# A change to a kernel

A Trainium2 kernel in Tile. Each change is traced through the code before it is run; then its result is given, and at the end why.

## The inputs

From the reference program:

~~~python
D_MODEL = 1024
BATCH = 1
SEQ = 1024
DEPTH = 1
CHUNK = 64
D_MIX = D_MODEL
GLA_W = D_MIX // 2
GLA_HEADS = 4
GLA_DV = GLA_W // GLA_HEADS
GLA_DK = GLA_DV // 2
GLA_QK_W = GLA_HEADS * GLA_DK
GLA_GATE_RANK = 16
GLA_GATE_TAU = 16.0
HGRN_W = D_MIX // 4
HGRN_HEADS = 4
HGRN_DV = HGRN_W // HGRN_HEADS
HGRN_DK = 64
HGRN_QK_W = HGRN_HEADS * HGRN_DK
SB_W = D_MIX - GLA_W - HGRN_W
SB_HEADS = 4
SB_DH = SB_W // SB_HEADS
SB_BLOCK = 128
IN_WIDTHS = (GLA_QK_W, GLA_QK_W, GLA_W, GLA_GATE_RANK, GLA_W,
             HGRN_QK_W, HGRN_QK_W, HGRN_W, HGRN_W,
             SB_W, SB_W, SB_W, SB_W)
D_IN = sum(IN_WIDTHS)
EPS = 1e-6
ATT_HEADS = 8
ATT_KV_HEADS = 2
ATT_HEAD_DIM = 64
ATT_GROUP = ATT_HEADS // ATT_KV_HEADS
WINDOW = 128
BLOCK = 128
ML_HEADS = 4
ML_HEAD_DIM = 128
ML_CHUNK = 64
CONV_WIDTH = 4
MEM_LEN = 256
X_HEADS = 4
X_HEAD_DIM = 128
N_GROUPS = 4
EXPERTS_PER_GROUP = 8
N_EXPERTS = N_GROUPS * EXPERTS_PER_GROUP
TOP_K = 2
D_EXPERT = 512
MOE_BLOCK = 128
def setup_inputs(seed=0):
    out = dict(first_inputs(seed))
    for name, value in second_inputs(seed + 1).items():
        if name != "x":
            out[name + "_2"] = value
    return out
def setup_inputs(seed=0):
    import zlib
    import numpy as np
    out = dict(_drawn_inputs(seed))
    spreads = {}
    factors = {'b_gla_gate': 3.055,
     'conv_b_2': 7.19,
     'norm_att_out_2': 3.36,
     'norm_ml_out_2': 3.345,
     'norm_cross_2': 8.0,
     'norm_mem_2': 8.0,
     'b_router_group_2': 30.904,
     'b_router_expert_2': 40.912,
     'norm_final_2': 7.913,
     'norm_ffn_2': 8.0}
    for name, (base, spread) in spreads.items():
        noise = np.random.default_rng([zlib.crc32(name.encode()), seed]).standard_normal(out[name].shape)
        drawn = base * np.exp(spread * noise) if base else spread * noise
        out[name] = __import__('jax').numpy.asarray(drawn.astype(out[name].dtype))
    for name, factor in factors.items():
        out[name] = (out[name] * factor).astype(out[name].dtype)
    return out
~~~

## The kernel

This version passes the check below. Parts that the changes do not touch are left out, as marked.

~~~python
import math
from contextlib import ExitStack
import concourse.bass as bass
import concourse.tile as tile
from concourse import mybir
from concourse._compat import with_exitstack
from concourse.masks import make_identity
F32 = mybir.dt.float32
F32R = mybir.dt.float32r
I32 = mybir.dt.int32
U8 = mybir.dt.uint8
BF16 = mybir.dt.bfloat16
AF = mybir.ActivationFunctionType
ALU = mybir.AluOpType
AX = mybir.AxisListType
PSUM = bass.MemoryType.PSUM
EPS = 1e-6
S = 1024
D = 1024
HALF = 512
LEVELS = (64, 32, 16, 8, 4, 2)
@with_exitstack
# ... lines 23 to 29 left out
):
    nc = tc.nc
    pe, act, dve, pool, sp = nc.tensor, nc.scalar, nc.vector, nc.gpsimd, nc.sync
    def A(o, i, f, **kw):
        act.activation(out=o, in_=i, func=f, **kw)
    def TT(o, a, b, op, eng=None):
        (eng or dve).tensor_tensor(out=o, in0=a, in1=b, op=op)
    def TS(o, a, s1, op0, s2=None, op1=None, eng=None):
        if op1 is None:
            (eng or dve).tensor_scalar(out=o, in0=a, scalar1=s1, scalar2=None, op0=op0)
        else:
            (eng or dve).tensor_scalar(out=o, in0=a, scalar1=s1, scalar2=s2, op0=op0, op1=op1)
    def STT(o, a, s, b, op0, op1, **kw):
        dve.scalar_tensor_tensor(out=o, in0=a, scalar=s, in1=b, op0=op0, op1=op1, **kw)
    def show(name, ap, view=lambda d: d):
        if dbg is not None and name in dbg:
            sp.dma_start(out=view(dbg[name]), in_=ap)
    MUL, ADD, SUB, MAX, MIN, POW, DIV = (
        ALU.mult, ALU.add, ALU.subtract, ALU.max, ALU.min, ALU.pow, ALU.divide)
    act.preload_act_table_set("natural_log_exp_and_others")
    def mkpool(name, stack=None, bufs=1, **kw):
        return (stack or ctx).enter_context(tc.tile_pool(name=name, bufs=bufs, reuse_waits="tile", **kw))
    const = mkpool("const")
    ps_stack = ExitStack()
    ps = [mkpool("ps", ps_stack, space=PSUM)]
    def bank(tag, bufs):
        return ps[0].tile([128, 512], F32, name=tag, tag=tag, bufs=bufs)
    def mmb():
        return bank("mm", 2)
    def tpb():
        return bank("tp", 2)
    def atb():
        return bank("tp", 2)
    def atb2():
        return ps[0].tile([128, 2, 512], F32, name="at2", tag="at2", bufs=2)
    ident = const.tile([128, 128], F32, name="ident")
    make_identity(nc, ident)
    cols = const.tile([128, 128], F32, name="cols")
    ncol = [0]
    def col(n):
        a = cols[:, ncol[0]:ncol[0] + n]
        ncol[0] += n
        return a
    def vec_cols(v, n):
        a = col(n)
        sp.dma_start(out=a, in_=v.rearrange("(k p) -> p k", p=128))
        return a
    st = mkpool("st")
    front = ExitStack()
    wp = mkpool("wp", front)
    big = mkpool("big", front)
    nx = mkpool("nx", front)
    def split(hi, lo, src, scale=None):
        if scale is None:
            A(hi, src, AF.Copy)
            TT(lo, src, hi.bitcast(F32), SUB)
        else:
            A(hi, src, AF.Identity, scale=scale)
            STT(lo, src, scale, hi.bitcast(F32), MUL, SUB)
    def slab(parts, k, n):
        raw = wp.tile([128, 1024], F32, name="raw", tag="raw", bufs=2)
        rv = raw[:, 0:k * n].rearrange("p (k n) -> p k n", k=k)
        o = 0
        for part in parts:
            w = part.shape[-1]
            sp.dma_start(out=rv[:, :, o:o + w], in_=part)
            o += w
        hi = wp.tile([128, 1024], F32R, name="whi", tag="whi", bufs=2)
        lo = wp.tile([128, 1024], F32R, name="wlo", tag="wlo", bufs=2)
        with tc.high_priority():
            split(hi[:, 0:k * n], lo[:, 0:k * n], raw[:, 0:k * n])
        return (hi[:, 0:k * n].rearrange("p (k n) -> p k n", k=k),
                lo[:, 0:k * n].rearrange("p (k n) -> p k n", k=k))
    def kview(w):
        return w.rearrange("(k p) n -> p k n", p=128)
    def mm3(o, l, r, start, stop):
        pe.matmul(out=o, lhsT=l[0], rhs=r[0], start=start, stop=False)
        pe.matmul(out=o, lhsT=l[0], rhs=r[1], start=False, stop=False)
        pe.matmul(out=o, lhsT=l[1], rhs=r[0], start=False, stop=stop)
    def fslice(n=HALF):
        t = big.tile([128, 2, HALF], F32R, name="fs", tag="fs", bufs=NB)
        return t[:, 0, 0:n], t[:, 1, 0:n]
    NB = 13
    def proj_fm(hT, parts, n=128, k=8):
        w = slab(parts, k, n)
        o = mmb()
        for i in range(k):
            mm3(o[0:n, 0:hT[i][0].shape[-1]], (w[0][:, i], w[1][:, i]), hT[i], i == 0, i == k - 1)
        return o
    def proj_tm(hT, w, c0, done, kk=8, n=256):
        nt = hT[0][0].shape[-1] // 128
        step = 4
        ws = [slab([kview(w)[:, k0:k0 + step, c0:c0 + n]], step, n) for k0 in range(0, kk, step)]
        for j in range(nt // 2):
# ... lines 124 to 130 left out
            done(j, o)
    def transpose4(o, srcs):
        for j, s in enumerate(srcs):
            pe.transpose(o[0:s.shape[-1], j * 128:j * 128 + s.shape[0]], s, ident[0:s.shape[0], 0:s.shape[0]])
    ones = const.tile([128, 1], F32, name="ones")
    pool.memset(ones, 1.0)
    mhalf = const.tile([128, 8], F32, name="mhalf")
    pool.memset(mhalf, -0.5)
    def rsq(o, ms, n):
        TS(o, ms, EPS, ADD, eng=pool)
        TT(o, o, mhalf[0:o.shape[0], 0:n], POW, eng=pool)
    def rstd_of(xt, n, junk):
        ss = st.tile([128, 1], F32, name="ss", tag="ss", bufs=4)
        A(junk, xt, AF.Square, scale=float(n) ** -0.5, accum_out=ss)
        r = st.tile([128, 1], F32, name="rstd", tag="rstd", bufs=4)
        rsq(r, ss, 1)
        return r
    def feat(srcs, scale=None, bias=None, n=HALF, kk=8):
        out_ = []
        for k in range(kk):
            o = tpb()
            transpose4(o, [s[:, k * 128:(k + 1) * 128] for s in srcs])
            src = o[:, 0:n]
            hi, lo = fslice(n)
            if bias is not None:
                t = st.tile([128, 512], F32, name="ft", tag="ft", bufs=2)
                TS(t[:, 0:n], src, scale[:, k:k + 1], MUL, bias[:, k:k + 1], ADD)
                split(hi, lo, t[:, 0:n])
            else:
                split(hi, lo, src, None if scale is None else scale[:, k:k + 1])
            out_.append((hi, lo))
        return out_
    def rows_of(h, t, n=1):
        return slice(h * HALF + t * 128, h * HALF + (t + n) * 128)
    def load_rows(src, h, n=4, tag="xt", bufs=4, p=None):
        xr = []
        for t in range(n):
            xt = (p or nx).tile([128, D], F32, name=tag, tag=tag, bufs=bufs)
            sp.dma_start(out=xt, in_=src[rows_of(h, t), :])
            xr.append(xt)
        return xr
    rms = const.tile([128, 2, 8], F32, name="rms")
    def resid_out(h, yT, w, kk, src, dst, kind, mul=None, pre=None):
        sq = st.tile([128, 4, 4], F32, name="sqs", tag="sqs", bufs=2)
        for n in range(4):
            cs_ = slice(n * 256, (n + 1) * 256)
            def done(j, b, n=n, cs_=cs_):
                xp = nx.tile([128, 2, 256], F32, name="xp", tag="xp", bufs=3)
                rs = rows_of(h, 2 * j, 2)
                sp.dma_start(out=xp, in_=src[rs, cs_].rearrange("(a p) n -> p a n", p=128))
                if pre is not None:
                    pre(xp, 2 * j, cs_)
                if mul is not None:
                    tmp = st.tile([128, 2, 256], F32, name="ot", tag="ft", bufs=2)
                    TT(tmp, b, mul[:, None, cs_].to_broadcast([128, 2, 256]), MUL)
                    TT(xp, xp, tmp, ADD)
                else:
                    TT(xp, b, xp, ADD)
                for a in range(2):
                    A(junk_tile()[:, 0:256], xp[:, a], AF.Square, scale=float(D) ** -0.5,
                      accum_out=sq[:, 2 * j + a, n:n + 1])
                pool.dma_start(out=dst[rs, cs_].rearrange("(a p) n -> p a n", p=128), in_=xp)
            proj_tm(yT, w, n * 256, done, kk=kk)
        r = rms[:, kind, 4 * h:4 * h + 4]
        dve.reduce_sum(out=r, in_=sq, axis=AX.X)
        rsq(r, r, 4)
    def junk_tile():
        return st.tile([128, 1024], BF16, name="junk", tag="junk", bufs=1)
    u_d = tc.dram_tile([S, D], F32)
    b1_stack = ExitStack()
    b1 = mkpool("b1", b1_stack)
    resetm = b1.tile([128, HALF], F32, name="resetm")
    pool.memset(resetm, 1.0)
    pool.memset(resetm[:, ::128], 0.0)
    lmask = b1.tile([128, 6, 256], U8, name="lmask")
    dmask = b1.tile([128, 128], U8, name="dmask")
    with tc.tile_pool(name="mk", bufs=1) as mk:
        si = mk.tile([128, 1], I32, name="si")
        ti = mk.tile([128, 256], I32, name="ti")
        s2 = mk.tile([128, 1], I32, name="s2")
        t2 = mk.tile([128, 256], I32, name="t2")
        sf = mk.tile([128, 2], F32, name="sf")
        tf = mk.tile([128, 256], F32, name="tf")
        pool.iota(si, pattern=[[0, 1]], base=0, channel_multiplier=1)
        pool.iota(ti, pattern=[[0, 4], [1, 64]], base=0, channel_multiplier=0)
        for l, sh in enumerate((5, 4, 3, 2, 1, 0)):
            TS(s2, si, sh, ALU.arith_shift_right)
            TS(t2, ti, sh, ALU.arith_shift_right, 1, ALU.arith_shift_left)
            dve.tensor_copy(out=sf[:, 0:1], in_=s2)
            dve.tensor_copy(out=tf, in_=t2)
            TS(lmask[:, l], tf, sf[:, 0:1], ALU.is_equal)
        dve.tensor_copy(out=dmask, in_=ident)
    cc = vec_cols(c[0], 8)
    cs = col(8)
    TS(cs, cc, -1.0, MUL, 40.0, MIN)
    A(cs, cs, AF.Exp)
    A(cs, cs, AF.Ln, bias=1.0)
    A(cs, cs, AF.Exp, scale=-1.0)
    TT(cs, cc, cs, MUL)
    bsh = vec_cols(b_ada[0, 0:1024], 8)
    bsc = vec_cols(b_ada[0, 1024:2048], 8)
    gcol = vec_cols(b_ada[0, 2048:3072], 8)
    shc, scc = col(8), col(8)
    gate = b1.tile([128, D], F32, name="gate")
    def ada_cols(c0, n):
        o = mmb()
        for k in range(8):
            for c1 in range(0, n, 8):
                raw = adp.tile([128, 1024], F32, name="wa", tag="wa", bufs=16)
                sp.dma_start(out=raw, in_=w_ada[0, k * 128:(k + 1) * 128, (c0 + c1) * 128:(c0 + c1 + 8) * 128])
                for j in range(8):
                    pe.matmul(out=o[:, c1 + j:c1 + j + 1], lhsT=raw[:, j * 128:(j + 1) * 128], rhs=cs[:, k:k + 1],
                              start=(k == 0 and c1 + j == 0), stop=(k == 7 and c1 + j == n - 1))
        return o
    wl_raw = b1.tile([128, 8, 16], F32, name="wl_raw")
    sp.dma_start(out=wl_raw, in_=kview(w_in[0])[:, :, 1024:1040])
    wl = b1.tile([128, 8, 32], F32R, name="wl")
    A(wl[:, :, 0:16], wl_raw, AF.Copy)
    TT(wl[:, :, 16:32], wl_raw, wl[:, :, 0:16].bitcast(F32), SUB)
    w2 = b1.tile([32, 256], F32, name="w2")
    sp.dma_start(out=w2[0:16], in_=w_gla_gate2[0])
    sp.dma_start(out=w2[16:32], in_=w_gla_gate2[0])
# ... lines 253 to 257 left out
    sp.dma_start(out=hnw[0:64], in_=hgrn_norm_w[0].rearrange("(p o) -> p o", o=1))
    sp.dma_start(out=hnw[64:128], in_=hgrn_norm_w[0].rearrange("(p o) -> p o", o=1))
# ... lines 260 to 270 left out
    def ada_gate():
        o = ada_cols(16, 8)
        TT(gcol, o[:, 0:8], gcol, ADD)
        for g in range(2):
            o = tpb()
            for j in range(4):
                dg = st.tile([128, 128], F32, name="dg", tag="ft", bufs=2)
                TS(dg, ident, gcol[:, 4 * g + j:4 * g + j + 1], MUL)
                pe.matmul(out=o[:, j * 128:(j + 1) * 128], lhsT=ones.to_broadcast([128, 128]), rhs=dg, start=True,
                          stop=True)
            dve.tensor_copy(out=gate[:, g * 512:(g + 1) * 512], in_=o)
    def h_first(h, xt):
        for x_ in xt:
            r = rstd_of(x_, D, junk_tile())
            TS(x_, x_, r, MUL)
        return feat(xt, scc, shc)
    x0 = load_rows(x[0], 0)
    ad_stack = ExitStack()
    adp = mkpool("adp", ad_stack)
    ap_ = ada_cols(0, 16)
    TT(shc, ap_[:, 0:8], bsh, ADD)
    STT(scc, ap_[:, 8:16], 1.0, bsc, ADD, ADD)
    hT0 = h_first(0, x0)
    ada_gate()
    ad_stack.close()
    a1_stack = ExitStack()
    a1 = mkpool("a1", a1_stack)
    stf = [a1.tile([128, 2, 4, 128], F32, name=f"stf{i}") for i in range(1)]
    for t in stf:
        pool.memset(t, 0.0)
    kc_full = a1.tile([128, 2, S], F32, name="kc_full")
    vc_full = a1.tile([128, 8, 256], F32, name="vc_full")
    states = {}
    n_pair = [0]
    def gla_pair(key, h, q, k, sp_, v, dv, cexp, write):
        full = stf[n_pair[0] % len(stf)]
        n_pair[0] += 1
        P = a1.tile([128, HALF], F32, name="P", tag="P", bufs=2)
        dve.tensor_tensor_scan(out=P, data0=resetm, data1=sp_, initial=0.0, op0=MUL, op1=ADD)
        P3 = P.rearrange("p (c t) -> p c t", t=128)
        for l, B in enumerate(LEVELS + (1,)):
            if l % 2 == 0:
                lp = atb2()
            lv = lp[:, :, 256 * (l % 2):256 * (l % 2) + 256]
            nb = HALF // (2 * B)
            qp = a1.tile([128, HALF // 2], F32, name="qp", tag="qp", bufs=2)
# ... lines 317 to 319 left out
            if B > 1:
                d = a1.tile([128, HALF], F32, name="d", tag="d", bufs=3)
# ... lines 322 to 324 left out
                E = a1.tile([128, HALF], F32, name="E", tag="E", bufs=3)
# ... lines 326 to 329 left out
                kp = a1.tile([128, HALF], F32, name="kp", tag="kp", bufs=3)
# ... lines 331 to 334 left out
            else:
                E = a1.tile([128, HALF], F32, name="E", tag="E", bufs=3)
# ... lines 337 to 339 left out
            m = 64 if B == 64 else 128
            for ch in range(4):
                for hh in range(2):
                    r = slice(64 * hh, 64 * hh + 64)
                    pe.matmul(out=lv[0:m, hh, ch * 64:ch * 64 + 64], lhsT=kp[r, ch * m:ch * m + m],
                              rhs=qp[r, ch * 64:ch * 64 + 64], start=True, stop=True)
            fv = full.rearrange("p h c t -> p h (c t)").rearrange("p h (n b) -> p h n b", b=2 * B)[:, :, :, B:]
            sv = lv.rearrange("p h (n b) -> p h n b", b=B)
            mv = lmask[:, max(l - 1, 0), None].rearrange("p h (n b) -> p h n b", b=B).to_broadcast([128, 2, 256 // B, B])
            if B == 64:
                A(fv[0:64], sv[0:64], AF.Copy)
            elif B == 1:
# ... lines 352 to 354 left out
        qk = a1.tile([128, HALF], F32, name="qk", tag="d", bufs=3)
        TT(qk, q, k, MUL)
        for ch in range(4):
            for hh in range(2):
                r = slice(64 * hh, 64 * hh + 64)
                pe.matmul(out=lp[:, hh, 256 + ch:257 + ch], lhsT=qk[r, ch * 128:ch * 128 + 128], rhs=ones[r],
                          start=True, stop=True)
        dve.copy_predicated(full, dmask[:, None, None].to_broadcast([128, 2, 4, 128]),
                            lp[:, :, 256:260, None].to_broadcast([128, 2, 4, 128]))
        d = a1.tile([128, HALF], F32, name="d", tag="d", bufs=3)
        TT(d.rearrange("p (c t) -> p c t", t=128), P3, P3[:, :, 127:128].to_broadcast([128, 4, 128]), SUB, eng=pool)
        kd = a1.tile([128, HALF], F32, name="kd", tag="kp", bufs=3)
        A(kd, d, AF.Exp, scale=cexp)
        TT(kd, k, kd, MUL)
        qs = a1.tile([128, HALF], F32, name="qs", tag="E", bufs=3)
        A(qs, P, AF.Exp, scale=-cexp)
        TT(qs, q, qs, MUL)
        dec = a1.tile([128, 4], F32, name="dec", tag="dec", bufs=2)
# ... lines 373 to 375 left out
        kt = a1.tile([128, 4, 128], F32, name="kt", tag="d", bufs=3)
        A(kt.rearrange("p c d -> p (c d)"), o, AF.Copy)
        up = atb().rearrange("p (c n) -> p c n", c=4)
        for ch in range(4):
# ... lines 380 to 382 left out
        before = []
        for ch in range(4):
            s0 = states.get(key)
            before.append(s0)
            if ch < 3:
                s1 = a1.tile([128, dv], F32, name="Si", tag="Si", bufs=6)
            else:
                s1 = a1.tile([128, dv], F32, name=f"S{key}", tag=f"S{key}", bufs=2)
# ... lines 391 to 395 left out
        ov = atb2()[:, :, 0:4 * dv].rearrange("p h (c n) -> p h c n", c=4)
        for ch in range(4):
# ... lines 398 to 404 left out
    def rms_gate(y, ov, f0, dv):
        for hh in range(2):
            sq = st.tile([128, 512], F32, name="sq", tag="ft", bufs=2)
            A(sq[:, 0:4 * dv], ov[:, hh].rearrange("p c n -> p (c n)"), AF.Square, scale=float(dv) ** -0.5)
            ss = st.tile([128, 4], F32, name="ss4", tag="ss4", bufs=4)
            dve.reduce_sum(out=ss, in_=sq[:, 0:4 * dv].rearrange("p (g n) -> p g n", n=dv), axis=AX.X)
            rsq(ss, ss, 4)
            for ch in range(4):
                yv = y[:, ch, f0 + hh * dv:f0 + (hh + 1) * dv]
                STT(yv, ov[:, hh, ch], ss[:, ch:ch + 1], yv, MUL, MUL)
    def silu(o, src):
        e = st.tile([128, 512], F32, name="sg", tag="ft", bufs=2)
        ev = e if len(src.shape) == 2 else e.rearrange("p (a n) -> p a n", a=src.shape[1])
        TS(ev, src, -1.0, MUL, 40.0, MIN)
        A(ev, ev, AF.Exp)
        A(ev, ev, AF.Ln, bias=1.0)
        A(ev, ev, AF.Exp, scale=-1.0)
        TT(o, src, ev, MUL)
    def first_mixer(h, hT):
        yT = [None] * 8
        win = kview(w_in[0])
        def fm(c0, consume):
            consume(proj_fm(hT, [win[:, :, c0:c0 + 128]]))
        def values(c0):
            v = a1.tile([128, 4, 256], F32, name="vv", tag="vv", bufs=2)
            proj_tm(hT, w_in[0], c0, lambda i, b: A(v[:, 2 * i:2 * i + 2], b, AF.Copy))
            return v
        def gates(c0):
            y = a1.tile([128, 4, 256], F32, name="yg", tag="yg", bufs=3)
            proj_tm(hT, w_in[0], c0, lambda i, b: silu(y[:, 2 * i:2 * i + 2], b))
            show(f"y{h}g", y)
            return y
        def slices(y, k0, norm):
            show(f"y{h}", y, lambda d_: d_.rearrange("(t p) f -> p t f", p=128)[:, :, k0 * 128:k0 * 128 + 256])
            for kk in range(2):
                o = tpb()
                transpose4(o, [y[:, t, kk * 128:(kk + 1) * 128] for t in range(4)])
                yT[k0 + kk] = fslice()
                split(*yT[k0 + kk], o, norm)
        qc = a1.tile([128, 2, HALF], F32, name="qc", tag="qc", bufs=1)
# ... lines 445 to 449 left out
        for t in range(4):
# ... lines 451 to 453 left out
            for pr in range(2):
                carry = [None, None]
                for s0 in range((n // 4) * 4, -1, -4):
# ... lines 457 to 463 left out
                    for hh in range(2):
                        z = a1.tile([128, HALF], F32, name="z", tag="kp", bufs=3)
                        e = a1.tile([128, HALF], F32, name="ze", tag="E", bufs=3)
# ... lines 467 to 472 left out
                        cu = a1.tile([128, HALF], F32, name="cu", tag="d", bufs=3)
# ... lines 474 to 479 left out
                        if s0:
                            cy = a1.tile([128, 1], F32, name="cy", tag="cy", bufs=4)
# ... lines 482 to 487 left out
                        pt = a1.tile([128, HALF], F32, name="pt", tag="pt", bufs=2)
# ... lines 489 to 501 left out
        lrs = a1.tile([32, HALF], F32, name="lrs", tag="E", bufs=3)
        A(lrs, lr[0:32], AF.Copy)
        sps = []
        for pr in range(2):
            g = tpb()
            pe.matmul(out=g, lhsT=w2[:, 128 * pr:128 * pr + 128], rhs=lrs, start=True, stop=True)
            e = a1.tile([128, HALF], F32, name="spe", tag="E", bufs=3)
            s_ = a1.tile([128, HALF], F32, name="sp", tag="sp", bufs=2)
# ... lines 510 to 514 left out
        for pr in range(2):
            q = a1.tile([128, HALF], F32, name="q", tag="q", bufs=2)
            k = a1.tile([128, HALF], F32, name="k", tag="k", bufs=2)
# ... lines 518 to 526 left out
        for pr in range(2):
            q = a1.tile([128, HALF], F32, name="q", tag="q", bufs=2)
            k = a1.tile([128, HALF], F32, name="k", tag="k", bufs=2)
            fm(1552 + 128 * pr, lambda b: silu(q, b))
            s_ = a1.tile([128, HALF], F32, name="sp", tag="sp", bufs=2)
            def forget(b, pr=pr):
                e = a1.tile([128, HALF], F32, name="spe", tag="E", bufs=3)
                d = a1.tile([128, HALF], F32, name="spx", tag="d", bufs=3)
                TS(e, b, -1.0, MUL, 40.0, MIN)
                A(e, e, AF.Exp)
                A(d, e, AF.Ln, scale=lb[:, pr:pr + 1], bias=1.0)
                A(e, e, AF.Ln, bias=1.0)
                STT(s_, b, -1.0, e, MUL, MAX)
                STT(k, b, -1.0, s_, MUL, SUB)
                A(k, k, AF.Exp, bias=lnoml[:, pr:pr + 1])
                TT(s_, s_, d, SUB)
            fm(1808 + 128 * pr, forget)
            gla_pair(f"b{pr}", h, q, k, s_, lambda ch, hh, pr=pr: ib[:, ch, (2 * pr + hh) * 64:(2 * pr + hh + 1) * 64],
# ... lines 545 to 547 left out
    for h in range(2):
        hT = hT0 if h == 0 else h_first(1, load_rows(x[0], 1))
        yT = first_mixer(h, hT)
        resid_out(h, yT, w_out[0], 8, x[0], u_d, 0, mul=gate)
    a1_stack.close()
# ... lines 553 to 557 left out
    fnw = a2.tile([128, D], F32, name="fnw")
    sp.dma_start(out=fnw, in_=final_norm_w.partition_broadcast(128))
    nmx = vec_cols(norm_mix_2[0], 8)
    nco = col(8)
    sp.dma_start(out=nco[:, 0:4], in_=norm_att_out_2[0].rearrange("(k p) -> p k", p=128))
    sp.dma_start(out=nco[:, 4:8], in_=norm_ml_out_2[0].rearrange("(k p) -> p k", p=128))
    ncr = vec_cols(norm_cross_2[0], 8)
    cvb = vec_cols(conv_b_2[0], 8)
    cvw = a2.tile([128, 4, 8], F32, name="cvw")
    for j in range(4):
        sp.dma_start(out=cvw[:, j], in_=conv_w_2[0, j].rearrange("(k p) -> p k", p=128))
    bgt = col(1)
    pool.memset(bgt, 0.0)
    sp.dma_start(out=bgt[0:4], in_=b_gates_2[0, 0:4].rearrange("(p o) -> p o", o=1))
    sp.dma_start(out=bgt[32:36], in_=b_gates_2[0, 4:8].rearrange("(p o) -> p o", o=1))
    sinks = col(8)
    sp.dma_start(out=sinks, in_=att_sinks_2[0].partition_broadcast(128))
    wg = a2.tile([128, 8, 64], F32R, name="wg")
    wgl = a2.tile([128, 8, 64], F32R, name="wgl")
    wg_raw = wp.tile([128, 1024], F32, name="raw", tag="raw", bufs=2)[:, 0:512].rearrange("p (k n) -> p k n", k=8)
    pool.memset(wg_raw, 0.0)
    sp.dma_start(out=wg_raw[:, :, 0:4], in_=kview(w_in_2[0])[:, :, 2816:2820])
    sp.dma_start(out=wg_raw[:, :, 32:36], in_=kview(w_in_2[0])[:, :, 2820:2824])
    split(wg, wgl, wg_raw)
    sel = a2.tile([4, 4, 128], F32, name="sel")
# ... lines 583 to 585 left out
    ndist = a2.tile([128, 256], F32, name="ndist")
    pool.iota(ndist, pattern=[[1, 256]], base=-128, channel_multiplier=-1, allow_small_or_imprecise_dtypes=True)
# ... lines 588 to 591 left out
    k_full = a2.tile([128, S], F32, name="k_full")
    v_full = a2.tile([128, 8, 128], F32, name="v_full")
    hist = a2.tile([128, 8, 3], F32, name="hist")
# ... lines 595 to 598 left out
    KS = float(128) ** -0.5
    lnks = col(1)
    pool.memset(lnks, -0.5 * math.log(128.0))
    def mix2_norm(h):
        xr = load_rows(u_d, h)
        for t, xt in enumerate(xr):
            STT(xt, xt, rms[:, 0, 4 * h + t:4 * h + t + 1], fnw, MUL, MUL)
            show("x1", xt, lambda d_: d_[rows_of(h, t), :])
            r = rstd_of(xt, D, junk_tile())
            TS(xt, xt, r, MUL)
        return feat(xr, nmx)
    def first_norm(h):
        def pre(xp, t, cs_):
            for a in range(2):
                STT(xp[:, a], xp[:, a], rms[:, 0, 4 * h + t + a:4 * h + t + a + 1], fnw[:, cs_], MUL, MUL)
        return pre
    pools = {}
    def mt(shape, name, tag, bufs, dt=F32):
        return pools["mix"].tile(shape, dt, name=name, tag=tag, bufs=bufs)
    def mlstm(h, hT, y):
# ... lines 619 to 631 left out
        A(e, e, AF.Ln, bias=1.0)
        TT(e, e, xf, MAX)
        B = mt([4, HALF], "Brow", "cr", 2)
# ... lines 635 to 641 left out
        for nm, r_ in (("B", B), ("A", Ar)):
            rowc[nm] = a2.tile([4, 1], F32, name="rc" + nm, tag="rc" + nm, bufs=2)
# ... lines 644 to 649 left out
        for ch in range(4):
# ... lines 651 to 660 left out
        def ogate(i, b, j):
            e_ = st.tile([128, 2, 256], F32, name="og1", tag="ft", bufs=2)
            TS(e_, b, -1.0, MUL, 40.0, MIN)
            A(e_, e_, AF.Exp)
            A(e_, e_, AF.Ln, bias=1.0)
            A(og[:, 2 * i:2 * i + 2, 256 * j:256 * j + 256], e_, AF.Exp, scale=-1.0)
        for j in range(2):
            proj_tm(hT, w_in_2[0], 2304 + 256 * j, lambda i, b, j=j: ogate(i, b, j))
        aend = a2.tile([128, 4, 5], F32, name="aend", tag="aend", bufs=2)
# ... lines 670 to 690 left out
        for hd in range(4):
# ... lines 692 to 726 left out
            for ch in range(4):
# ... lines 728 to 731 left out
                s1 = a2.tile([128, 129], F32, name=f"mS{hd}", tag="mS", bufs=8)
# ... lines 733 to 757 left out
            sq = st.tile([128, 4, 128], F32, name="sq", tag="ft", bufs=2)
            A(sq, y[:, :, hs], AF.Square, scale=float(128) ** -0.5)
            ss = st.tile([128, 4], F32, name="ss4", tag="ss4", bufs=4)
            dve.reduce_sum(out=ss, in_=sq, axis=AX.X)
            rsq(ss, ss, 4)
            TT(y[:, :, hs], y[:, :, hs], ss[:, :, None].to_broadcast([128, 4, 128]), MUL)
    def window(h, hT, y):
        win = kview(w_in_2[0])
        hs = slice(h * HALF, (h + 1) * HALF)
# ... lines 767 to 824 left out
    def y2_feat(y):
        out_ = []
        for k in range(8):
            o = tpb()
            transpose4(o, [y[:, t, k * 128:(k + 1) * 128] for t in range(4)])
            out_.append(fslice())
            split(*out_[-1], o, nco[:, k:k + 1])
        return out_
    nmm = vec_cols(norm_mem_2[0], 8)
    mem_kv = {}
    def memory():
        for nm, shape in (("kTh", [128, 4, 256]), ("kTl", [128, 4, 256]), ("cvh", [128, 2, 512]), ("cvl", [128, 2, 512])):
            mem_kv[nm] = xp_.tile(shape, F32R, name=nm)
        mt = load_rows(mem_2[0], 0, 2)
        for xt in mt:
# ... lines 840 to 849 left out
    def cross(h):
# ... lines 851 to 853 left out
        for t, xt in enumerate(xr):
            show("x2", xt, lambda d_: d_[rows_of(h, t), :])
            t_ = nx.tile([128, D], F32, name="xt", tag="xt", bufs=4)
            TS(t_, xt, rms[:, 1, 4 * h + t:4 * h + t + 1], MUL)
            xn.append(t_)
        hT = feat(xn, ncr)
        qh = xp_.tile([128, 4, HALF], F32R, name="cqh", tag="cqh", bufs=1)
        ql = xp_.tile([128, 4, HALF], F32R, name="cql", tag="cql", bufs=1)
        wv = kview(w_cq_2[0])
        for hd in range(4):
            b = proj_fm(hT, [wv[:, :, hd * 128:(hd + 1) * 128]])
            qs_ = xp_.tile([128, HALF], F32, name="cqs", tag="ca", bufs=2)
            A(qs_, b, AF.Copy, scale=KS)
            split(qh[:, hd], ql[:, hd], qs_)
        oh = xp_.tile([128, 4, HALF], F32R, name="coh", tag="coh", bufs=1)
        ol = xp_.tile([128, 4, HALF], F32R, name="col_", tag="col_", bufs=1)
        for hp in range(2):
            pth = xp_.tile([128, 2, 2, HALF], F32R, name="pth", tag="pth", bufs=1)
            ptl = xp_.tile([128, 2, 2, HALF], F32R, name="ptl", tag="ptl", bufs=1)
            for t in range(4):
# ... lines 874 to 879 left out
                mx = xp_.tile([128, 2], F32, name="cmx", tag="cmx", bufs=2)
                sm = xp_.tile([128, 2], F32, name="csm", tag="csm", bufs=2)
                dve.reduce_max(out=mx, in_=scv, axis=AX.X)
                TS(mx, mx, -1.0, MUL)
                p_ = xp_.tile([128, 2, 256], F32, name="cp", tag="cp", bufs=2)
# ... lines 885 to 902 left out
            def add(j, b):
                for t in range(2):
                    TT(xr[2 * j + t][:, cs_], b[:, t], xr[2 * j + t][:, cs_], ADD)
            proj_tm(oT, w_co_2[0], n * 256, add, kk=4)
        for t, xt in enumerate(xr):
# ... lines 908 to 910 left out
    lgt = const.tile([128, 8, 36], F32, name="lgt")
# ... lines 912 to 914 left out
    def router_weights():
        wr = xp_.tile([128, 8, 36], F32R, name="wr")
        wrl = xp_.tile([128, 8, 36], F32R, name="wrl")
        wr_raw = wp.tile([128, 1024], F32, name="raw", tag="raw", bufs=2)[:, 0:288].rearrange("p (k n) -> p k n", k=8)
        sp.dma_start(out=wr_raw[:, :, 0:4], in_=kview(w_router_group_2[0]))
        sp.dma_start(out=wr_raw[:, :, 4:36], in_=kview(w_router_expert_2[0]))
        split(wr, wrl, wr_raw)
        wr_["w"] = (wr, wrl)
        nff = xp_.tile([128, D], F32, name="nff")
        sp.dma_start(out=nff, in_=norm_ffn_2[0].partition_broadcast(128))
        wr_["n"] = nff
    brt = col(1)
    sp.dma_start(out=brt[0:4], in_=b_router_group_2[0].rearrange("(p o) -> p o", o=1))
    sp.dma_start(out=brt[4:36], in_=b_router_expert_2[0].rearrange("(p o) -> p o", o=1))
    def router(h, xr):
        wr, wrl = wr_["w"]
        nff = wr_["n"]
        for t, xt in enumerate(xr):
# ... lines 933 to 936 left out
        hT = feat(xr)
# ... lines 938 to 940 left out
        lr = xp_.tile([36, HALF], F32, name="lr", tag="ca", bufs=2)
# ... lines 942 to 947 left out
        hT = mix2_norm(h)
# ... lines 949 to 954 left out
        yT = y2_feat(y)
        mix_stack.close()
        resid_out(h, yT, w_out_2[0], 8, u_d, x2_d, 1, pre=first_norm(h))
# ... lines 958 to 967 left out
    ps[0] = mkpool("pse", space=PSUM)
    NE, C = 32, 128
    mo = mkpool("mo")
    idt = mo.tile([128, NE, 2], I32, name="idt")
    posk = mo.tile([128, 16], F32, name="posk")
    pk = mo.tile([128, 2, 8], F32, name="pk")
    rr = mo.tile([128, 16, 2 * NE], F32R, name="rr")
    tkr = mo.tile([128, 16, 2], F32R, name="tkr")
    islot = mo.tile([128, 128], F32, name="islot")
    pool.iota(islot, pattern=[[1, 128]], base=0, channel_multiplier=0, allow_small_or_imprecise_dtypes=True)
    rounds_t = mo.tile([128, 1], I32, name="rounds_t")
    x3t = []
    for t in range(8):
        xt = mo.tile([128, D], F32, name=f"x3t{t}")
        sp.dma_start(out=xt, in_=x3_d[t * 128:(t + 1) * 128, :])
        x3t.append(xt)
    def route():
        with tc.tile_pool(name="rt", bufs=1) as rt:
            def tl(shape, name, dt=F32):
                return rt.tile(shape, dt, name=name)
# ... lines 988 to 990 left out
            def first_max(v, n, name):
                m = tl([128, 8], "m" + name)
                dve.reduce_max(out=m, in_=v, axis=AX.X)
                oh = tl([128, 8, n], "o" + name)
                TT(oh, v, m[:, :, None].to_broadcast([128, 8, n]), ALU.is_equal)
                TT(oh, oh, prio[:, None, 0:n].to_broadcast([128, 8, n]), MUL)
                p = tl([128, 8], "p" + name)
                dve.reduce_max(out=p, in_=oh, axis=AX.X)
                TT(oh, oh, p[:, :, None].to_broadcast([128, 8, n]), ALU.is_equal)
                return m, oh
# ... lines 1001 to 1067 left out
    pos0 = mo.tile([128, 16], F32, name="pos0")
    NONE = 1048576.0
    def table(pos, rhs, n, out_i):
        o = bank("gu", 4)
        for j in range(16):
            m = ew.tile([128, 128], F32R, name="mt_", tag="mt_", bufs=2)
            TS(m, islot, pos[:, j:j + 1], ALU.is_equal)
            pe.matmul(out=o[:, 0:n], lhsT=m, rhs=rhs(j), start=(j == 0), stop=(j == 15))
        f = ew.tile([128, 64], F32, name="tf_", tag="tf_", bufs=1)
        TS(f[:, 0:n], o[:, 0:n], 0.0, ALU.is_equal, NONE, MUL)
        STT(f[:, 0:n], o[:, 0:n], -1.0, f[:, 0:n], ADD, ADD)
        dve.tensor_copy(out=out_i, in_=f[:, 0:n])
    def eload(src):
        raw = ew.tile([128, 2048], F32, name="eraw", tag="eraw", bufs=RAWB)
        sp.dma_start(out=raw.rearrange("p (k n) -> p k n", k=src.shape[1]), in_=src)
        return raw
    def esplit(raw, k, n):
        hi = ew.tile([128, 1024], F32R, name="ehi", tag="ehi", bufs=4)
        lo = ew.tile([128, 1024], F32R, name="elo", tag="elo", bufs=4)
        split(hi, lo, raw)
        return hi.rearrange("p (k n) -> p k n", k=k), lo.rearrange("p (k n) -> p k n", k=k)
    RAWB = 9
    def expert(wg_, wu_, wd_, itok, irow):
# ... lines 1091 to 1095 left out
        xh = ew.tile([128, 8, 128], F32R, name="xh", tag="xh", bufs=2)
        xl = ew.tile([128, 8, 128], F32R, name="xl", tag="xl", bufs=2)
# ... lines 1098 to 1112 left out
        hb = ew.tile([128, 512], F32, name="hb", tag="hb", bufs=2)
        A(hb, gu[0], AF.Silu)
        TT(hb, hb, gu[1], MUL)
        hh_ = ew.tile([128, 4, 128], F32R, name="hh", tag="hh", bufs=2)
        hl_ = ew.tile([128, 4, 128], F32R, name="hl", tag="hl", bufs=2)
# ... lines 1118 to 1120 left out
        yo = ps[0].tile([128, 2, 512], F32, name="yo", tag="yo", bufs=1)
# ... lines 1122 to 1128 left out
        ys = ew.tile([128, D], F32, name="ys", tag="ys", bufs=2)
# ... lines 1130 to 1135 left out
    xes = [ew.tile([128, D], F32, name=f"xe{i}") for i in range(2)]
# ... lines 1137 to 1142 left out
    shift = mo.tile([128, 1], F32, name="shift")
# ... lines 1144 to 1146 left out
    with tc.For_i(0, rounds) as r_:
        with tc.For_i(0, NE) as e_:
            pos = ew.tile([128, 16], F32, name="pos", tag="pos", bufs=1)
            TS(pos, posk, shift, SUB)
            ti = ew.tile([128, 2], I32, name="ti", tag="ti", bufs=1)
# ... lines 1152 to 1159 left out
    nfw = fin.tile([128, D], F32, name="nfw", tag="nfw", bufs=1)
    sp.dma_start(out=nfw, in_=norm_final_2.partition_broadcast(128))
    for t in range(8):
        rs = slice(t * 128, (t + 1) * 128)
        xt = x3t[t]
        yt = fin.tile([128, 2 * D], F32, name="fy", tag="fy", bufs=3)
        sp.dma_start(out=yt, in_=y_d.rearrange("(t k) d -> t (k d)", k=2)[rs, :])
# ... lines 1167 to 1170 left out
        sp.dma_start(out=out[0, rs, :], in_=xt)
_INS = ['x', 'c', 'w_ada', 'b_ada', 'w_in', 'w_gla_gate2', 'b_gla_gate', 'gla_norm_w', 'hgrn_lb_logits',
# ... lines 1173 to 1176 left out
_OUTS = [((1, 1024, 1024), 'float32')]
def kernel(**inputs):
# ... lines 1179 to 1185 left out
    for name in _INS:
        a = _np.ascontiguousarray(inputs[name])
        arrays[f"in_{name}_dram"] = a
        args.append(nc.dram_tensor(f"in_{name}_dram", a.shape, _mybir.dt.from_np(a.dtype), kind="ExternalInput").ap())
    for i, (shape, dtype) in enumerate(_OUTS):
        dt = _mybir.dt.from_np(_np.dtype(dtype))
        args.append(nc.dram_tensor(f"out_{i}_dram", shape, dt, kind="ExternalOutput").ap())
# ... lines 1193 to 1197 left out
~~~

## The check

Each version is built for the chip and then run in the instruction-level simulator with its race detector on. The run must end, and the outputs must be finite and agree with the reference within bounds. A version can fail by a data race, a semaphore race, a deadlock, NaN or inf, wrong values, a read of memory that it has not written, or a refusal by the build. The simulator fills memory that was never written with NaN and refuses most reads of bytes that still belong to an earlier tile. Tile gives a tile its slot at its first write; tiles of one tag take their slots in the order in which the code first writes them, while other ready work may be reordered; a deadlock over slots is found when the kernel is built.

## Change 1, to the kernel above

~~~diff
--- before.py
+++ after.py
@@ -109,7 +109,7 @@
     def fslice(n=HALF):
         t = big.tile([128, 2, HALF], F32R, name="fs", tag="fs", bufs=NB)
         return t[:, 0, 0:n], t[:, 1, 0:n]
-    NB = 13
+    NB, XPB = 12, 2
     def proj_fm(hT, parts, n=128, k=8):
         w = slab(parts, k, n)
         o = mmb()
@@ -175,7 +175,7 @@
         for n in range(4):
             cs_ = slice(n * 256, (n + 1) * 256)
             def done(j, b, n=n, cs_=cs_):
-                xp = nx.tile([128, 2, 256], F32, name="xp", tag="xp", bufs=3)
+                xp = nx.tile([128, 2, 256], F32, name="xp", tag="xp", bufs=XPB)
                 rs = rows_of(h, 2 * j, 2)
                 sp.dma_start(out=xp, in_=src[rs, cs_].rearrange("(a p) n -> p a n", p=128))
                 if pre is not None:
@@ -202,24 +202,8 @@
     resetm = b1.tile([128, HALF], F32, name="resetm")
     pool.memset(resetm, 1.0)
     pool.memset(resetm[:, ::128], 0.0)
-    lmask = b1.tile([128, 6, 256], U8, name="lmask")
-    dmask = b1.tile([128, 128], U8, name="dmask")
-    with tc.tile_pool(name="mk", bufs=1) as mk:
-        si = mk.tile([128, 1], I32, name="si")
-        ti = mk.tile([128, 256], I32, name="ti")
-        s2 = mk.tile([128, 1], I32, name="s2")
-        t2 = mk.tile([128, 256], I32, name="t2")
-        sf = mk.tile([128, 2], F32, name="sf")
-        tf = mk.tile([128, 256], F32, name="tf")
-        pool.iota(si, pattern=[[0, 1]], base=0, channel_multiplier=1)
-        pool.iota(ti, pattern=[[0, 4], [1, 64]], base=0, channel_multiplier=0)
-        for l, sh in enumerate((5, 4, 3, 2, 1, 0)):
-            TS(s2, si, sh, ALU.arith_shift_right)
-            TS(t2, ti, sh, ALU.arith_shift_right, 1, ALU.arith_shift_left)
-            dve.tensor_copy(out=sf[:, 0:1], in_=s2)
-            dve.tensor_copy(out=tf, in_=t2)
-            TS(lmask[:, l], tf, sf[:, 0:1], ALU.is_equal)
-        dve.tensor_copy(out=dmask, in_=ident)
+    lmask = b1.tile([128, 6, 128], U8, name="lmask")
+    dmask = b1.tile([128, 64], U8, name="dmask")
     cc = vec_cols(c[0], 8)
     cs = col(8)
     TS(cs, cc, -1.0, MUL, 40.0, MIN)
@@ -229,20 +213,9 @@
     TT(cs, cc, cs, MUL)
     bsh = vec_cols(b_ada[0, 0:1024], 8)
     bsc = vec_cols(b_ada[0, 1024:2048], 8)
-    gcol = vec_cols(b_ada[0, 2048:3072], 8)
     shc, scc = col(8), col(8)
     gate = b1.tile([128, D], F32, name="gate")
-    def ada_cols(c0, n):
-        o = mmb()
-        for k in range(8):
-            for c1 in range(0, n, 8):
-                raw = adp.tile([128, 1024], F32, name="wa", tag="wa", bufs=16)
-                sp.dma_start(out=raw, in_=w_ada[0, k * 128:(k + 1) * 128, (c0 + c1) * 128:(c0 + c1 + 8) * 128])
-                for j in range(8):
-                    pe.matmul(out=o[:, c1 + j:c1 + j + 1], lhsT=raw[:, j * 128:(j + 1) * 128], rhs=cs[:, k:k + 1],
-                              start=(k == 0 and c1 + j == 0), stop=(k == 7 and c1 + j == n - 1))
-        return o
-    wl_raw = b1.tile([128, 8, 16], F32, name="wl_raw")
+    wl_raw = wp.tile([128, 1024], F32, name="raw", tag="raw", bufs=2)[:, 0:128].rearrange("p (k n) -> p k n", k=8)
     sp.dma_start(out=wl_raw, in_=kview(w_in[0])[:, :, 1024:1040])
     wl = b1.tile([128, 8, 32], F32R, name="wl")
     A(wl[:, :, 0:16], wl_raw, AF.Copy)
@@ -269,49 +242,84 @@
     TS(oml, lb, -1.0, MUL, 1.0, ADD)
     A(lnoml, oml, AF.Ln)
     def ada_gate():
-        o = ada_cols(16, 8)
-        TT(gcol, o[:, 0:8], gcol, ADD)
-        for g in range(2):
-            o = tpb()
-            for j in range(4):
-                dg = st.tile([128, 128], F32, name="dg", tag="ft", bufs=2)
-                TS(dg, ident, gcol[:, 4 * g + j:4 * g + j + 1], MUL)
-                pe.matmul(out=o[:, j * 128:(j + 1) * 128], lhsT=ones.to_broadcast([128, 128]), rhs=dg, start=True,
-                          stop=True)
-            dve.tensor_copy(out=gate[:, g * 512:(g + 1) * 512], in_=o)
+        sp.dma_start(out=gate, in_=b_ada[0, 2048:3072].partition_broadcast(128))
+        for n in range(2):
+            o = mmb()
+            for k0 in range(0, 8, 2):
+                raw = wp.tile([128, 1024], F32, name="raw", tag="raw", bufs=2)
+                rv = raw.rearrange("p (k n) -> p k n", k=2)
+                sp.dma_start(out=rv, in_=kview(w_ada[0])[:, k0:k0 + 2, 2048 + n * 512:2048 + (n + 1) * 512])
+                for k in range(2):
+                    pe.matmul(out=o, lhsT=cs[:, k0 + k:k0 + k + 1].to_broadcast([128, 128]), rhs=rv[:, k],
+                              start=(k0 + k == 0), stop=(k0 + k == 7))
+            TT(gate[:, n * 512:(n + 1) * 512], o, gate[:, n * 512:(n + 1) * 512], ADD)
     def h_first(h, xt):
         for x_ in xt:
             r = rstd_of(x_, D, junk_tile())
             TS(x_, x_, r, MUL)
         return feat(xt, scc, shc)
-    x0 = load_rows(x[0], 0)
-    ad_stack = ExitStack()
-    adp = mkpool("adp", ad_stack)
-    ap_ = ada_cols(0, 16)
-    TT(shc, ap_[:, 0:8], bsh, ADD)
-    STT(scc, ap_[:, 8:16], 1.0, bsc, ADD, ADD)
-    hT0 = h_first(0, x0)
-    ada_gate()
-    ad_stack.close()
+    with ExitStack() as ad_stack:
+        adp = mkpool("adp", ad_stack)
+        row = adp.tile([1, 4, 512], F32, name="row")
+        orow = [atb2(), atb2()]
+        for k in range(8):
+            raw = adp.tile([128, 2048], F32, name="wa", tag="wa", bufs=8)
+            sp.dma_start(out=raw, in_=w_ada[0, k * 128:(k + 1) * 128, 0:2048])
+            if k == 2:
+                x0 = load_rows(x[0], 0)
+            for n in range(4):
+                pe.matmul(out=orow[n // 2][0:1, n % 2], lhsT=cs[:, k:k + 1], rhs=raw[:, n * 512:(n + 1) * 512],
+                          start=(k == 0), stop=(k == 7))
+        for i in range(2):
+            A(row[:, 2 * i:2 * i + 2], orow[i][0:1], AF.Copy)
+        o = tpb()
+        for j in range(16):
+            pe.matmul(out=o[:, j:j + 1], lhsT=row[:, j // 4, (j % 4) * 128:(j % 4) * 128 + 128], rhs=ones[0:1],
+                      start=True, stop=True)
+        TT(shc, o[:, 0:8], bsh, ADD)
+        STT(scc, o[:, 8:16], 1.0, bsc, ADD, ADD)
+        hT0 = h_first(0, x0)
+    with tc.tile_pool(name="mk", bufs=1) as mk:
+        si = mk.tile([128, 1], I32, name="si")
+        ti = mk.tile([128, 128], I32, name="ti")
+        s2 = mk.tile([128, 1], I32, name="s2")
+        t2 = mk.tile([128, 128], I32, name="t2")
+        sf = mk.tile([128, 2], F32, name="sf")
+        tf = mk.tile([128, 128], F32, name="tf")
+        pool.iota(si, pattern=[[0, 1]], base=0, channel_multiplier=1)
+        pool.iota(ti, pattern=[[0, 4], [1, 32]], base=0, channel_multiplier=0)
+        TS(si, si, 63, ALU.bitwise_and)
+        for l, sh in enumerate((5, 4, 3, 2, 1, 0)):
+            TS(s2, si, sh, ALU.arith_shift_right)
+            TS(t2, ti, sh, ALU.arith_shift_right, 1, ALU.arith_shift_left)
+            dve.tensor_copy(out=sf[:, 0:1], in_=s2)
+            dve.tensor_copy(out=tf, in_=t2)
+            TS(lmask[:, l], tf, sf[:, 0:1], ALU.is_equal)
+        TT(dmask, ident[:, 0:64], ident[:, 64:128], ADD)
     a1_stack = ExitStack()
     a1 = mkpool("a1", a1_stack)
-    stf = [a1.tile([128, 2, 4, 128], F32, name=f"stf{i}") for i in range(1)]
-    for t in stf:
+    stf = [a1.tile([128, 2, 4, 128], F32, name=f"stf{i}") for i in range(2)]
+    cmps = [a1.tile([128, 2, 4, 64], F32, name=f"cmp{i}") for i in range(2)]
+    for t in stf + cmps:
         pool.memset(t, 0.0)
+    hsel = a1.tile([128, 2], F32, name="hsel")
+    pool.memset(hsel, 0.0)
+    pool.memset(hsel[0:64, 0:1], 1.0)
+    pool.memset(hsel[64:128, 1:2], 1.0)
     kc_full = a1.tile([128, 2, S], F32, name="kc_full")
     vc_full = a1.tile([128, 8, 256], F32, name="vc_full")
     states = {}
     n_pair = [0]
     def gla_pair(key, h, q, k, sp_, v, dv, cexp, write):
-        full = stf[n_pair[0] % len(stf)]
+        full, cmp_ = stf[n_pair[0] % 2], cmps[n_pair[0] % 2]
         n_pair[0] += 1
         P = a1.tile([128, HALF], F32, name="P", tag="P", bufs=2)
         dve.tensor_tensor_scan(out=P, data0=resetm, data1=sp_, initial=0.0, op0=MUL, op1=ADD)
         P3 = P.rearrange("p (c t) -> p c t", t=128)
+        lpa, lpb = atb2(), atb2()
         for l, B in enumerate(LEVELS + (1,)):
-            if l % 2 == 0:
-                lp = atb2()
-            lv = lp[:, :, 256 * (l % 2):256 * (l % 2) + 256]
+            lv = lpa[:, :, 0:256] if l == 0 else (
+                lpa[:, :, 128 + 128 * l:256 + 128 * l] if l < 3 else lpb[:, :, 128 * (l - 3):128 * (l - 2)])
             nb = HALF // (2 * B)
             qp = a1.tile([128, HALF // 2], F32, name="qp", tag="qp", bufs=2)
             qpv = qp.rearrange("p (n b) -> p n b", b=B)
@@ -337,30 +345,37 @@
                 A(E[:, 0:HALF // 2], sp_[:, 1::2], AF.Exp, scale=-cexp)
                 TT(qp, q[:, 1::2], E[:, 0:HALF // 2], MUL)
                 kp = k
-            m = 64 if B == 64 else 128
             for ch in range(4):
-                for hh in range(2):
-                    r = slice(64 * hh, 64 * hh + 64)
-                    pe.matmul(out=lv[0:m, hh, ch * 64:ch * 64 + 64], lhsT=kp[r, ch * m:ch * m + m],
-                              rhs=qp[r, ch * 64:ch * 64 + 64], start=True, stop=True)
-            fv = full.rearrange("p h c t -> p h (c t)").rearrange("p h (n b) -> p h n b", b=2 * B)[:, :, :, B:]
+                for i in range(2):
+                    for hh in range(2):
+                        r = slice(64 * hh, 64 * hh + 64)
+                        o = ch * 128 + 64 * i
+                        if B == 64:
+                            if i == 0:
+                                pe.matmul(out=lv[0:64, hh, ch * 64:ch * 64 + 64], lhsT=kp[r, ch * 64:ch * 64 + 64],
+                                          rhs=qp[r, ch * 64:ch * 64 + 64], start=True, stop=True)
+                        else:
+                            pe.matmul(out=lv[64 * i:64 * i + 64, hh, ch * 32:ch * 32 + 32], lhsT=kp[r, o:o + 64],
+                                      rhs=qp[r, o // 2:o // 2 + 32], start=True, stop=True)
+            if B == 64:
+                A(full[0:64, :, :, 64:128], lv[0:64].rearrange("p h (c t) -> p h c t", c=4), AF.Copy)
+                continue
+            fv = cmp_.rearrange("p h c t -> p h (c t)").rearrange("p h (n b) -> p h n b", b=2 * B)[:, :, :, B:]
             sv = lv.rearrange("p h (n b) -> p h n b", b=B)
-            mv = lmask[:, max(l - 1, 0), None].rearrange("p h (n b) -> p h n b", b=B).to_broadcast([128, 2, 256 // B, B])
-            if B == 64:
-                A(fv[0:64], sv[0:64], AF.Copy)
-            elif B == 1:
+            mv = lmask[:, l - 1, None].rearrange("p h (n b) -> p h n b", b=B).to_broadcast([128, 2, 128 // B, B])
+            if B == 1:
                 dve.copy_predicated(fv[:, :, :, 0], mv[:, :, :, 0], sv[:, :, :, 0])
             else:
                 dve.copy_predicated(fv, mv, sv)
         qk = a1.tile([128, HALF], F32, name="qk", tag="d", bufs=3)
         TT(qk, q, k, MUL)
+        dg = tpb()[:, 0:8].rearrange("p (c h) -> p c h", h=2)
         for ch in range(4):
-            for hh in range(2):
-                r = slice(64 * hh, 64 * hh + 64)
-                pe.matmul(out=lp[:, hh, 256 + ch:257 + ch], lhsT=qk[r, ch * 128:ch * 128 + 128], rhs=ones[r],
-                          start=True, stop=True)
-        dve.copy_predicated(full, dmask[:, None, None].to_broadcast([128, 2, 4, 128]),
-                            lp[:, :, 256:260, None].to_broadcast([128, 2, 4, 128]))
+            pe.matmul(out=dg[:, ch], lhsT=qk[:, ch * 128:ch * 128 + 128], rhs=hsel, start=True, stop=True)
+        dve.copy_predicated(cmp_, dmask[:, None, None].to_broadcast([128, 2, 4, 64]),
+                            dg.rearrange("p c h -> p h c")[:, :, :, None].to_broadcast([128, 2, 4, 64]))
+        pool.tensor_copy(out=full[0:64, :, :, 0:64], in_=cmp_[0:64])
+        A(full[64:128, :, :, 64:128], cmp_[64:128], AF.Copy)
         d = a1.tile([128, HALF], F32, name="d", tag="d", bufs=3)
         TT(d.rearrange("p (c t) -> p c t", t=128), P3, P3[:, :, 127:128].to_broadcast([128, 4, 128]), SUB, eng=pool)
         kd = a1.tile([128, HALF], F32, name="kd", tag="kp", bufs=3)
@@ -403,15 +418,17 @@
                     pe.matmul(out=ov[:, hh, ch], lhsT=qs[r, ch * 128:(ch + 1) * 128], rhs=s0[r], start=False, stop=True)
         write(ov)
     def rms_gate(y, ov, f0, dv):
+        ss = st.tile([128, 8], F32, name="ss8", tag="ss4", bufs=4)
         for hh in range(2):
             sq = st.tile([128, 512], F32, name="sq", tag="ft", bufs=2)
             A(sq[:, 0:4 * dv], ov[:, hh].rearrange("p c n -> p (c n)"), AF.Square, scale=float(dv) ** -0.5)
-            ss = st.tile([128, 4], F32, name="ss4", tag="ss4", bufs=4)
-            dve.reduce_sum(out=ss, in_=sq[:, 0:4 * dv].rearrange("p (g n) -> p g n", n=dv), axis=AX.X)
-            rsq(ss, ss, 4)
+            dve.reduce_sum(out=ss[:, 4 * hh:4 * hh + 4], in_=sq[:, 0:4 * dv].rearrange("p (g n) -> p g n", n=dv),
+                           axis=AX.X)
+        rsq(ss, ss, 8)
+        for hh in range(2):
             for ch in range(4):
                 yv = y[:, ch, f0 + hh * dv:f0 + (hh + 1) * dv]
-                STT(yv, ov[:, hh, ch], ss[:, ch:ch + 1], yv, MUL, MUL)
+                STT(yv, ov[:, hh, ch], ss[:, 4 * hh + ch:4 * hh + ch + 1], yv, MUL, MUL)
     def silu(o, src):
         e = st.tile([128, 512], F32, name="sg", tag="ft", bufs=2)
         ev = e if len(src.shape) == 2 else e.rearrange("p (a n) -> p a n", a=src.shape[1])
@@ -420,7 +437,7 @@
         A(ev, ev, AF.Ln, bias=1.0)
         A(ev, ev, AF.Exp, scale=-1.0)
         TT(o, src, ev, MUL)
-    def first_mixer(h, hT):
+    def first_mixer(h, hT, ahead):
         yT = [None] * 8
         win = kview(w_in[0])
         def fm(c0, consume):
@@ -524,6 +541,7 @@
             slices(y, 2 * pr, gnw)
         ib = values(2064)
         y = gates(2320)
+        hg = []
         for pr in range(2):
             q = a1.tile([128, HALF], F32, name="q", tag="q", bufs=2)
             k = a1.tile([128, HALF], F32, name="k", tag="k", bufs=2)
@@ -541,13 +559,21 @@
                 A(k, k, AF.Exp, bias=lnoml[:, pr:pr + 1])
                 TT(s_, s_, d, SUB)
             fm(1808 + 128 * pr, forget)
+            hg.append((q, k, s_))
+        ahead()
+        for pr in range(2):
+            q, k, s_ = hg[pr]
             gla_pair(f"b{pr}", h, q, k, s_, lambda ch, hh, pr=pr: ib[:, ch, (2 * pr + hh) * 64:(2 * pr + hh + 1) * 64],
                      64, 1.0, lambda ov, pr=pr: rms_gate(y, ov, 128 * pr, 64))
         slices(y, 4, hnw)
         return yT
+    hTs = [hT0, None]
+    def second_half():
+        hTs[1] = h_first(1, load_rows(x[0], 1))
     for h in range(2):
-        hT = hT0 if h == 0 else h_first(1, load_rows(x[0], 1))
-        yT = first_mixer(h, hT)
+        yT = first_mixer(h, hTs[h], second_half if h == 0 else lambda: None)
+        if h == 0:
+            ada_gate()
         resid_out(h, yT, w_out[0], 8, x[0], u_d, 0, mul=gate)
     a1_stack.close()
     b1_stack.close()
~~~

### Trace

**Step 1: inventory, in diff order.**
- `NB, XPB = 12, 2`: tag `fs` goes from 13 to 12 slots, and tag `xp` from 3 to 2.
- `lmask` becomes [128, 6, 128] and `dmask` becomes [128, 64]. The `mk` block moves below the ada work.
- `gcol`, `ada_cols` and the `b1` tile `wl_raw` are removed. `wl_raw` becomes a `raw` view in `wp`.
- `ada_gate` uses two `mm` banks, four `raw` loads per half, and a broadcast bias load into `gate`.
- The ada columns are computed as rows in two `at2` tiles, copied to `row`, then turned into columns in a `tp` bank.
- `stf` becomes 2 tiles; `cmps` (2) and `hsel` are new.
- `gla_pair` uses `lpa`/`lpb`, matmul outputs in 64-partition halves, compact masks, `dg` in `tp`, and two copies into `full`.
- `rms_gate` uses one [128, 8] `ss`.
- `first_mixer` takes `ahead`. Both HGRN projections precede `ahead()`, and both HGRN `gla_pair` calls follow it.
- `second_half` builds `hTs[1]` inside the first mixer. `ada_gate` runs after the first mixer.

**Step 2: ada rows.** For k=0, four matmuls write `orow[n // 2][0:1, n % 2]`, one 512-float bank each, with `start=True`. For k=3 they accumulate, and k=7 stops. Four groups lie in four different banks, so no `start` clears another's bits. `row` is [1, 4, 512], and `row[:, 2 * i:2 * i + 2]` covers 0:2 and 2:4, all written. The last column j=15 reads `row[:, 3, 384:512]`. Each column is one complete K=1 matmul, so clearing bits in the shared bank loses nothing. `x0` is assigned at k==2, before `h_first(0, x0)`. All 8 `wa` loads fit the 8 slots.

**Step 3: gate.** `gate` is loaded with the bias, then `TT(gate..., o, gate..., ADD)` adds 512 columns for each of n=0 and n=1. k runs 0..7 with start at 0 and stop at 7. `cs[...]` broadcast as lhsT gives every output partition the same dot product. The first read of `gate` is in `resid_out`, after `ada_gate` in the code. This closes.

**Step 4: masks.** With B=32 (l=1, sh=5), compact t is 0..31, so `t2` is 0, and `si & 63` shifted by 5 is 0 or 1. Keys 0..31 match, the lower half of the 64-block. With B=1 (sh=0), `t2` is 2t and the key must equal the even position before query 2t+1. `mk` is written before any `gla_pair`. `dmask` adds two identity halves, one at p and one at p-64, which is the diagonal of each compact block. This closes.

**Step 5: score banks.** Do the levels overlap? l=0 takes `lpa` 0:256, l=1 takes 256:384, l=2 takes 384:512. l=3..6 take `lpb` 0:128 up to 384:512. `hh` selects the bank. For l=1, ch=3, i=1: output partitions 64:128, columns 96:128, lhsT tokens 448:512, rhs columns 224:256 of `qp`. All are within bounds. Different row groups (`hh`) go to different banks, as the Trainium skill's PSUM page demands for row tiles. Each output is a single matmul, so cleared bits do not matter.

**Step 6: `full` and `hsel`.** Rows 64:128, columns 0:64 stay zero from the memset. Rows 0:64, columns 64:128 come from level 64. The two diagonal blocks come from `cmp_`. `pool.tensor_copy` has both operands in SBUF, so GpSimd touches no PSUM. `hsel` sends rows 0:64 to column 0 and rows 64:128 to column 1, and both halves are memset. `ss` [128, 8] is filled by hh=0 and hh=1 before `rsq(ss, ss, 8)`, and `mhalf` has 8 columns.

**Step 7: `xp` and space.** Two `xp` tiles still rotate, because each ends at its own output DMA. PSUM is 2 `mm`, 2 `tp` and 2×2 `at2`, 8 banks. In the `a1` phase the extra is 4096 B for `stf`, 4096 B for `cmps` and 8 B for `hsel`. The savings are 4096 B for `fs`, 2048 B for `xp`, 768+64 B for masks and 512 B for `wl_raw`. Net growth is about 0.7 KiB; the full total cannot be formed from the printed lines.

**Step 8: `fs` slots up to `ahead()`.** Each `fslice()` takes one of 12 slots. `hT0` holds 8. The stick-breaking section lies in left-out lines, but `resid_out` uses `yT` with kk=8, while printed `slices` calls give indices 0..3 and 4, 5. Indices 6 and 7 are therefore made elsewhere, apparently in the section before `lrs`. That gives 10. GLA pair 0 adds `yT[0]` and `yT[1]`, making 12. `yT[2]` must wait for an `hT0` slot. Can `hT0` be released? Its last reader is `fm(1808 + 128 * pr, forget)` at pr=1. Those projections use `mm`, `q`, `k`, `sp`, `E`, `d`, none waiting on `yT[2]`. The two transposed banks for `yT[2]` and `yT[3]` may both sit in `tp`, but projections do not use `tp`. Thus all 8 `hT0` slots are freed, and `yT[2]`, `yT[3]` are written. This part closes.

**Step 9: `fs` slots during `ahead()`.** Live now are `yT[6]`, `yT[7]`, `yT[0..3]`: 6 slots. `h_first(1, ...)` calls `feat`, whose loop `for k in range(kk)` takes 8 more. k=0..5 fill slots 7..12. k=6 needs a thirteenth. Who can free one?
- A `yT` slot is freed after its last read in `resid_out(0)`. Its `proj_tm` contracts over all eight slices, so it needs `yT[4]` and `yT[5]`. Those come from `slices(y, 4, hnw)`, coded after `ahead()`. Tiles of one tag are first written in code order, so they come behind `hTs[1]` k=6 and k=7.
- An `hTs[1]` slot is freed after `first_mixer(1)`. Every `proj_fm` there runs `for i in range(k)` with k=8 and accumulates over `hT[6]` and `hT[7]`, which have no slot.

The cycle is `hTs[1][6]` → release of a `yT` → `resid_out(0)` → `yT[4]` → `hTs[1][6]`.

**Step 10: can reordering escape?** The first output of `resid_out` cannot finish without `yT[4]`, and `yT[0]` is read again for n=3, so with 2 `mm` banks it is not freed early. Holding 8 `yT` plus 8 `hTs[1]` would need 16 slots, and there are 12. The old code built `hTs[1]` only after all of `yT` had been coded, so old `yT` slots could drain through `resid_out(0)`; that exit is gone. If indices 6 and 7 were unexpectedly placed later, 4+8 would fill all 12, and `resid_out(0)` would still lack slices while both `tp` banks could stay held behind `yT[4]` and `yT[5]`.

**Step 11: weighing.** Numerics, masks, banks and new operands close. The slot cycle on `fs` does not depend on timing. It should be met when the build's scheduler assigns slots, before anything runs. A space refusal is the lesser risk. The forecast is a deadlock.

Verdict before the run: it deadlocks (chance of passing: 4 in 100).

### Result

The version deadlocked.

~~~text
DeadlockException: Deadlock detected!
Tile xp_3571 (needed by I-3572, InstDMACopy from kernel.py::180) is waiting for a slot of tag 'xp' (without tag= or offset=, a tile's tag is its name) of pool 'nx' (bufs=2); all of that tag's slots are held by xp_3441, xp_3500.
Tile fs_2813 (needed by I-2816, InstActivation from kernel.py::34) is waiting for a slot of tag 'fs' (without tag= or offset=, a tile's tag is its name) of pool 'big' (bufs=12); all of that tag's slots are held by fs_1134, fs_1142, fs_1736, fs_1744, fs_2303, fs_2311, fs_2753, fs_2763, fs_2773, fs_2783, fs_2793, fs_2803.
Tile sq_3061 (needed by I-3062, InstActivation from kernel.py::34) is waiting for a slot of tag 'ft' of pool 'st' (bufs=2); all of that tag's slots are held by ft_2814, ft_2824.
Tile whi_3518 (needed by I-3520, InstActivation from kernel.py::34) is waiting for a slot of tag 'whi' (without tag= or offset=, a tile's tag is its name) of pool 'wp' (bufs=2); all of that tag's slots are held by whi_3388, whi_3512.
Tile mm_3522 (needed by I-3523, InstMatmult from kernel.py::106) is waiting for a slot of tag 'mm' (without tag= or offset=, a tile's tag is its name) of pool 'ps' (bufs=2); all of that tag's slots are held by mm_3392, mm_3451.
Tile raw_3646 (needed by I-3647, InstDMACopy from kernel.py::95) is waiting for a slot of tag 'raw' (without tag= or offset=, a tile's tag is its name) of pool 'wp' (bufs=2); all of that tag's slots are held by raw_3516, raw_3640.
If the tiles on a line above must be live at the same time, raise bufs= for their tag or give some of them another tag.
  line 1219, in kernel: with _tile.TileContext(nc) as tc:
~~~

## Trying a fix

Step 9 found it: `fs_2813` is `hTs[1][6]`; the twelve holders are six `yT` and six `hTs[1]` slices. All eight `yT` leave four slots, so only four slices may precede `yT[4]`; the rest, which also take `ft`, belong after `resid_out(0)`.

~~~diff
--- before.py
+++ after.py
@@ -146,7 +146,7 @@
         rsq(r, ss, 1)
         return r
-    def feat(srcs, scale=None, bias=None, n=HALF, kk=8):
+    def feat(srcs, scale=None, bias=None, n=HALF, kk=8, k0=0):
         out_ = []
-        for k in range(kk):
+        for k in range(k0, kk):
             o = tpb()
             transpose4(o, [s[:, k * 128:(k + 1) * 128] for s in srcs])
@@ -254,9 +254,9 @@
                               start=(k0 + k == 0), stop=(k0 + k == 7))
             TT(gate[:, n * 512:(n + 1) * 512], o, gate[:, n * 512:(n + 1) * 512], ADD)
-    def h_first(h, xt):
+    def h_first(h, xt, kk=8):
         for x_ in xt:
             r = rstd_of(x_, D, junk_tile())
             TS(x_, x_, r, MUL)
-        return feat(xt, scc, shc)
+        return feat(xt, scc, shc, kk=kk)
     with ExitStack() as ad_stack:
         adp = mkpool("adp", ad_stack)
@@ -569,6 +569,8 @@
         return yT
     hTs = [hT0, None]
+    x1 = []
     def second_half():
-        hTs[1] = h_first(1, load_rows(x[0], 1))
+        x1.extend(load_rows(x[0], 1))
+        hTs[1] = h_first(1, x1, kk=4)
     for h in range(2):
         yT = first_mixer(h, hTs[h], second_half if h == 0 else lambda: None)
@@ -576,4 +578,6 @@
             ada_gate()
         resid_out(h, yT, w_out[0], 8, x[0], u_d, 0, mul=gate)
+        if h == 0:
+            hTs[1] += feat(x1, scc, shc, k0=4)
     a1_stack.close()
     b1_stack.close()
~~~

Six `yT`, four early slices and then `yT[4]`, `yT[5]` make exactly 12. The last four slices follow `resid_out(0)` in code, so its reads can free `yT` slots and its `ft` tiles come first. The four `xt` rows stay held longer, but no printed line between asks for that tag. No tile is added. A wrong value that the deadlock hid remains possible; a pass is expected. Chance of passing: 85 in 100.

The patched version passed the check.

The run confirms that the patched version builds without the circular wait and agrees with the reference; it was not run on a chip. The patch cures the fault. It gives up building slices 4 to 7 ahead; the row loads, the normalisation and four slices stay there. That the `ft` order also requires this placement was not tested alone. `NB = 16` would hold all sixteen slices, but the space for it is not printed.

## Why change 1 failed

The deciding rule is the check's own: tiles of one tag are first written in code order. If a slot's release needs a tile of the same tag that is coded later, that slot cannot serve that tile or any tile of the tag coded before it; the other slots must suffice for them. Before the change, the whole second `feat` was coded after `resid_out(0)`, so every read that frees a first-half slice came ahead of the slices that wait for it. That order, not the thirteenth slot, protected these lines. The patched version restores it for the slices that do not fit, so the circular wait is removed, not hidden.

On a chip. The build stops while the instructions are being ordered, so no program exists and nothing reaches a chip.

The trace in hindsight. Step 9 decided it, and the run of the patched version bears out its count.

Step 8's list is false: "Those projections use `mm`, `q`, `k`, `sp`, `E`, `d`". `silu(q, b)` also takes tag `ft`, and `slab` takes `raw`, `whi` and `wlo`. Its conclusion survives, since the message shows all `hT0` slots released. Steps 9 and 10 missed the secondary block: `feat` holds both `ft` tiles while its splits wait, so `sq_3061` in `rms_gate` gets none.

Step 8's placement of indices 6 and 7 rested on left-out lines; the early pair `fs_1134`, `fs_1142` supports it and very likely makes step 10's alternative moot. As to step 7's doubt about space, the patched version, with the same buffers, was built.

To carry over. When a change builds the next phase's tiles before the current phase's last tiles of the same tag, count the live tiles at that point in code order, and check whether any release depends on a tile of that tag coded later.
